# A recurrent, mixture-of-experts, mLSTM and attention stack with feed-forward layers

A Trainium2 kernel in Tile, and a series of changes to it. Each change is traced through the code, then its result is given.

The kernel carries 256 tokens of width 1024 through an RG-LRU block, a 32-expert layer, an mLSTM and an attention block, with feed-forward layers and layer norms between them. `Stream` moves weight chunks by DMA into pool `sp` and `prep_one` splits those not marked `raw` into fp16 high and low halves in pool `hp`, so that `mm3` forms each product from three matmuls. Matmul results go to PSUM through pool `pj` (four slots of one tag) and pool `po` (one slot for each of the tags `po00` to `po11`), and ScalarE and VectorE evacuate them. `ln_t` transposes a normalised token tile through `po` and applies gain and bias, and the `fill` callbacks start the next block's matmuls on it. The body runs under `tc.manual_schedule()`, while Tile assigns slots at first writes and generates the semaphores.

## The inputs

The reference program's inputs, by name, type and shape:

~~~text
x: float32 [1, 256, 1024]
rec_w_in: float32 [1, 1024, 2560]
rec_conv_w: float32 [1, 4, 1280]
rec_conv_b: float32 [1, 1280]
rec_w_r: float32 [1, 16, 80, 80]
rec_b_r: float32 [1, 1280]
rec_w_i: float32 [1, 16, 80, 80]
rec_b_i: float32 [1, 1280]
rec_lambda: float32 [1, 1280]
rec_w_out: float32 [1, 1280, 1024]
att_w_qkv: float32 [0, 1024, 1536]
att_sinks: float32 [0, 16]
att_w_o: float32 [0, 1024, 1024]
moe_w_group: float32 [1, 1024, 4]
moe_b_group: float32 [1, 4]
moe_w_expert: float32 [1, 1024, 32]
moe_b_expert: float32 [1, 32]
moe_w1: float32 [1, 32, 1024, 512]
moe_w3: float32 [1, 32, 1024, 512]
moe_w2: float32 [1, 32, 512, 1024]
ln_g: float32 [1, 2, 1024]
ln_b: float32 [1, 2, 1024]
ffn_w_in_2: float32 [2, 2, 1024, 5632]
ffn_w_out_2: float32 [2, 2, 2816, 1024]
ln_g_2: float32 [2, 3, 1024]
ln_b_2: float32 [2, 3, 1024]
ml_w_in_2: float32 [1, 1024, 3088]
ml_gate_b_2: float32 [1, 16]
ml_norm_g_2: float32 [1, 1024]
ml_w_out_2: float32 [1, 1024, 1024]
at_w_in_2: float32 [1, 1024, 1536]
at_sink_2: float32 [1, 16]
at_w_out_2: float32 [1, 1024, 1024]
~~~

## The kernel

This version passes the check below. Parts that the changes do not touch are left out, as marked.

~~~python
import math
from contextlib import ExitStack
import numpy as np
import concourse.bass as bass
import concourse.tile as tile
from concourse import mybir
F32 = mybir.dt.float32
F16 = mybir.dt.float16
I32 = mybir.dt.int32
AF = mybir.ActivationFunctionType
OP = mybir.AluOpType
AX = mybir.AxisListType.X
P = 128
S = 256
D = 1024
KD = D // P
NT = S // P
D_RNN = 1280
CT = D_RNN // P
BW = 80
N_EXP = 32
CAP = 32
D_EXP = 512
D_FF = 2816
NF = D_FF // P
H = 4
DV = 256
NQ = 16
HD = 64
EPS = 1e-5
ALPHA1 = 2.0 ** 0.25
ALPHA2 = 4.0 ** 0.25
WIN = 128
BIG = 1e30
SW = 256.0
SX = 16.0
SH = 4.0
SY = 4.0
CE = 2048
RAW = 2
GATE_PAIRS = [[kt for kt in range(CT)
# ... lines 42 to 44 left out
N_PAIRS = sum(len(x) for x in GATE_PAIRS)
GATE_M_PER_CHUNK = 5
GATE_COLS = max(sum(len(x) for x in GATE_PAIRS[m:m + GATE_M_PER_CHUNK])
                for m in range(0, CT, GATE_M_PER_CHUNK)) * P
class Stream:
# ... lines 50 to 62 left out
    def add(self, ap, cols, kind, pool="s"):
        self.chunks.append((ap, cols, kind, pool))
        return len(self.chunks) - 1
    def _slot(self, pool, c, dtype):
# ... lines 67 to 72 left out
        if pool == "s":
            return self.spool.tile([P, CE], F32, tag="w", name=f"ws{c}")
        if dtype == F32:
            return self.hpool.tile([P, CE], F32, tag="wp", name=f"wm{c}")
        return self.hpool.tile([P, 2, CE], F16, tag="wp", name=f"wp{c}")
    def _free(self, pool, c):
        for e in self.live[pool]:
            if e[0] == c:
                e[1] = True
# ... lines 82 to 97 left out
    def give(self, name, ap):
        self.given[name] = ap
        self.loads()
    def prep_one(self):
        c = self.prep_at
        if c >= len(self.chunks):
            return False
        ap, cols, kind, pool = self.chunks[c]
        if kind == "raw":
            self.prep_at += 1
            return True
        if c not in self.stage:
            self.loads()
            if c not in self.stage:
                return False
        t = self._slot("h", c, F16)
        if t is None:
            return False
        w = self.stage.pop(c)
        scale = kind
        h = cols // 2
        for a, b in ((0, h), (h, cols)):
            self.nc.scalar.activation(t[:, 0, a:b], w[:, a:b], AF.Copy, scale=scale)
            self.nc.vector.scalar_tensor_tensor(t[:, 1, a:b], w[:, a:b], scale, t[:, 0, a:b],
                                                op0=OP.mult, op1=OP.subtract)
        self.pair[c] = t
        self._free(pool, c)
        self.prep_at += 1
        return True
    def pump(self, n=1):
        self.loads()
        if not self.hold:
            for _ in range(n):
                if self.prep_at >= self.limit or not self.prep_one():
                    break
        self.loads()
    def get(self, c):
        while self.prep_at <= c:
            if not self.prep_one():
                raise RuntimeError(f"chunk {c} cannot be had")
        self.loads()
        if self.chunks[c][2] == "raw":
            return self.stage[c]
        return self.pair[c]
# ... lines 142 to 149 left out
class Build:
    def __init__(self, tc, ins, out, ns=7, nh=7, stages=None):
        self.tc, self.nc, self.i, self.out = tc, tc.nc, ins, out
        self.ns, self.nh = ns, nh
        self.stages = stages
    def mm3(self, ps, w, x, first, last, swap=False):
        mm = self.nc.tensor.matmul
        wh, wl = w
        xh, xl = x
        a = ((wh, xh), (wl, xh), (wh, xl))
        for n, (l, r) in enumerate(a):
            mm(ps, l, r, start=first and n == 0, stop=last and n == 2)
    def run(self):
        with ExitStack() as ctx:
            tc, nc = self.tc, self.nc
            ctx.enter_context(tc.manual_schedule())
            self.cp = ctx.enter_context(tc.tile_pool(name="cp", bufs=1))
            self.act = ctx.enter_context(tc.tile_pool(name="act", bufs=1))
            sp = ctx.enter_context(tc.tile_pool(name="sp", bufs=self.ns))
            hp = ctx.enter_context(tc.tile_pool(name="hp", bufs=self.nh))
            self.pj = ctx.enter_context(tc.tile_pool(name="pj", bufs=4, space=bass.MemoryType.PSUM))
            self.po = ctx.enter_context(tc.tile_pool(name="po", bufs=1, space=bass.MemoryType.PSUM))
# ... lines 172 to 175 left out
    def bank(self, name):
        return self.pj.tile([P, 512], F32, tag="pj", name=name)
# ... lines 178 to 180 left out
        def seq(key, ap, kind):
            self.c[key] = [st.add(ap[n], ap.shape[-1], kind) for n in range(ap.shape[0])]
# ... lines 183 to 215 left out
    def const_tile(self, shape, dtype, name):
        return self.cp.tile(shape, dtype, name=name)
    def consts(self):
        nc, i = self.nc, self.i
        self.st.loads()
        jp = self.const_tile([P, P], I32, "jp")
        nc.gpsimd.iota(jp, pattern=[[1, P]], base=0, channel_multiplier=-1)
        self.ident = self.const_tile([P, P], F32, "ident")
        nc.vector.tensor_scalar(self.ident, jp, 0.0, None, op0=OP.is_equal)
        self.jp = jp
        self.rp = self.const_tile([P, 9, CT], F32, "rp")
        nc.scalar.dma_start(self.rp, i["rec_par"])
        self.lnc = self.const_tile([P, 2, 8, KD], F32, "lnc")
        nc.scalar.dma_start(self.lnc, i["ln_col"])
        self.lns = self.const_tile([P, 2, 8, KD], F32, "lns")
        nc.vector.tensor_scalar(self.lns, self.lnc, SX, None, op0=OP.mult)
        self.mhalf = self.const_tile([P, 1], F32, "mhalf")
        nc.gpsimd.memset(self.mhalf, -0.5)
        self.gb = self.const_tile([64, 2], F32, "gb")
        nc.scalar.dma_start(self.gb, i["ml_gb"])
        self.sk = self.const_tile([P, NQ // 2, 4], F32, "sk")
        self.xa = self.act.tile([P, NT, D], F32, name="xa")
        nc.scalar.dma_start(self.xa, i["x_tok"])
        self.xhl = self.act.tile([P, CE], F32, name="xhl")
        xhl = self.xhl.bitcast(F16).rearrange("p (a k s) -> p a k s", a=2, k=KD)
        self.xh, self.xl = xhl[:, 0], xhl[:, 1]
        self.rr = self.act.tile([P, NT, D], F32, name="rr")
    def ln_rows(self, n):
        t = self.act.tile([P, 2, D], F32, tag="lnr", name=f"lnr{n}")
        self.nc.gpsimd.dma_start(t, self.i["ln_row"][n:n + 1].to_broadcast([P, 2, D]))
        self.lnr = t
    def rstd(self, out, var, eps):
        nc = self.nc
        nc.gpsimd.tensor_scalar_add(out, var, eps)
        nc.gpsimd.tensor_tensor(out, out, self.mhalf.to_broadcast(list(out.shape)), op=OP.pow)
    def ln_a(self, n, tt, src, rc):
        nc = self.nc
        r = self.rr[:, tt]
        mv = self.ln_stats(n, tt, r, [
            lambda h=h: nc.vector.scalar_tensor_tensor(r[:, h * 512:(h + 1) * 512], self.xa[:, tt, h * 512:(h + 1) * 512],
                                                       rc, src[h], op0=OP.mult, op1=OP.add) for h in range(2)])
        return r, mv
    def ln_stats(self, n, tt, r, make):
        nc = self.nc
        stt = self.act.tile([P, 2, 6], F32, tag="bst", bufs=2, name=f"bst{n}_{tt}")
        mv = self.act.tile([P, 3], F32, tag="mv", bufs=2, name=f"mv{n}_{tt}")
# ... lines 262 to 267 left out
    def ln_z(self, z, r, mv, eps):
        self.rstd(mv[:, 2:3], mv[:, 1:2], eps)
        for h in range(2):
            s = slice(h * 512, (h + 1) * 512)
            self.nc.vector.tensor_scalar(z[:, s], r[:, s], mv[:, 0:1], mv[:, 2:3], op0=OP.subtract, op1=OP.mult)
        return z
    def ln_t(self, n, tt, z, split=True, defer=False):
        nc = self.nc
        tab = self.lns if split else self.lnc
        xs = self.act.tile([P, KD, P], F32, tag="xs", bufs=2, name=f"xs{n}_{tt}")
        t0 = tt * P
        ps = [self.po.tile([P, 512], F32, tag=f"po{tt}{h}", name=f"lt{n}_{tt}{h}") for h in range(2)]
        def high(h):
            ks = slice(4 * h, 4 * h + 4)
            nc.scalar.activation(self.xh[:, ks, t0:t0 + P], xs[:, ks, :], AF.Copy)
        for h in range(2):
            for k in range(4):
                kk = 4 * h + k
                nc.tensor.transpose(ps[h][:, k * P:(k + 1) * P], z[:, kk * P:(kk + 1) * P], self.ident)
        for h in range(2):
            for k in range(4):
                kk = 4 * h + k
                src, g, b = ps[h][:, k * P:(k + 1) * P], tab[:, 0, n, kk:kk + 1], tab[:, 1, n, kk:kk + 1]
                if k == 3:
                    nc.scalar.activation(xs[:, kk, :], src, AF.Identity, scale=g, bias=b)
                else:
                    nc.vector.tensor_scalar(xs[:, kk, :], src, g, b, op0=OP.mult, op1=OP.add)
            if split and not defer:
                high(h)
        def lows():
            for h in range(2):
                ks = slice(4 * h, 4 * h + 4)
                nc.vector.tensor_tensor(self.xl[:, ks, t0:t0 + P], xs[:, ks, :], self.xh[:, ks, t0:t0 + P],
                                        op=OP.subtract)
        def both():
            high(0)
            high(1)
            lows()
        if defer:
            return xs, both
        if split:
            lows()
        return xs
    def ln_x(self, tt, z):
        nc = self.nc
        nc.gpsimd.tensor_tensor(self.xa[:, tt], z, self.lnr[:, 0], op=OP.mult)
        nc.gpsimd.tensor_tensor(self.xa[:, tt], self.xa[:, tt], self.lnr[:, 1], op=OP.add)
    def ln_final(self, tt, r, mv, eps):
# ... lines 316 to 320 left out
        for n, s in enumerate(sl):
            nc.vector.scalar_tensor_tensor(r[:, s], r[:, s], mv[:, 2:3], self.lnr[:, 1, s], op0=OP.mult, op1=OP.add)
            (nc.sync, nc.scalar)[n].dma_start(self.out[tt * P:(tt + 1) * P, s], r[:, s])
    def x3(self, k, ts=slice(0, S)):
        return self.xh[:, k, ts], self.xl[:, k, ts]
    def wpair(self, t, a, b):
        return t[:, 0, a:b], t[:, 1, a:b]
    def out_proj(self, n, key, yh, yl, nk, scale, alpha, fill, split=True, final=False, order=None, hooks={}):
        nc, st = self.nc, self.st
        ids = self.c[key]
        lead = min(6, nk - 1)
        po = [[self.po.tile([P, 512], F32, tag=f"po{t}{h}", name=f"po{n}_{t}{h}") for h in range(2)] for t in range(2)]
        used = {}
        def step(t, k):
            c = ids[k // 2]
            w = st.get(c)
            o = (k % 2) * D
            for h in range(2):
                self.mm3(po[t][h], (yh[:, k, t * P:(t + 1) * P], yl[:, k, t * P:(t + 1) * P]),
                         self.wpair(w, o + h * 512, o + h * 512 + 512), k == 0, k == nk - 1)
            used[c] = used.get(c, 0) + 1
            if used[c] == 4:
                st.done(c)
            if t == 0 or used[c] == 4:
                st.pump(2)
        rc, eps = alpha * scale, EPS * scale * scale
        if order is None:
            order = [(0, k) for k in range(lead)]
            for k in range(lead, nk):
                order += [(0, k), (1, k - lead)]
        for m, (t, k) in enumerate(order):
            if m in hooks:
                hooks[m]()
            if m == len(order) - 4:
                st.hold = True
            step(t, k)
        rest = [k for k in range(nk) if (1, k) not in order]
        r0, mv0 = self.ln_a(n, 0, po[0], rc)
        if final:
            self.ln_final(0, r0, mv0, eps)
            for k in rest:
                step(1, k)
            r1, mv1 = self.ln_a(n, 1, po[1], rc)
            self.ln_final(1, r1, mv1, eps)
            return
        z0 = self.ln_z(r0, r0, mv0, eps)
        for k in rest[:-2]:
            step(1, k)
        xs0 = self.ln_t(n, 0, z0, split)
        self.ln_x(0, z0)
        step(1, nk - 2)
        step(1, nk - 1)
        r1, mv1 = self.ln_a(n, 1, po[1], rc)
        z1 = self.ln_z(r1, r1, mv1, eps)
        fill(0, 0, xs0)
        st.hold = False
        st.pump(1)
        xs1 = self.ln_t(n, 1, z1, split)
        self.ln_x(1, z1)
        fill(0, 1, xs0)
        fill(1, 0, xs1)
        fill(1, 1, xs1)
    def rglru(self):
        nc, st, i = self.nc, self.st, self.i
        with ExitStack() as ctx:
            wk = ctx.enter_context(self.tc.tile_pool(name="rg", bufs=2))
            xc = wk.tile([P, CT, S], F32, bufs=1, name="xc")
            aa = wk.tile([P, CT, S], F32, bufs=1, name="aa")
            vv = wk.tile([P, CT, S], F32, bufs=1, name="vv")
            mm_ = wk.tile([P, CT, S], F32, bufs=1, name="mm_")
# ... lines 391 to 415 left out
            g = wk.tile([P, 6, CT], F32, bufs=1, name="rgp")
# ... lines 417 to 424 left out
            xrp = [wk.tile([P, S + 4], F32, bufs=1, name=f"xrp{n}") for n in range(3)]
# ... lines 426 to 429 left out
            def gate(m):
# ... lines 431 to 444 left out
                tr = wk.tile([P, S], F32, name=f"tr{m}", tag="tr")
                ti = wk.tile([P, S], F32, name=f"ti{m}", tag="ti")
# ... lines 447 to 472 left out
            def gelu(m):
                gl[m] = wk.tile([P, S], F32, name=f"gl{m}", tag="tr")
                nc.scalar.activation(gl[m], ps.pop(m)[:, :S], AF.Gelu_apprx_tanh, scale=inv)
            yb = {}
            def mix(m):
                nc.vector.tensor_tensor(vv[:, m], vv[:, m], mm_[:, m], op=OP.mult)
                nc.vector.tensor_tensor_scan(vv[:, m], aa[:, m], vv[:, m], 0.0, op0=OP.mult, op1=OP.add)
                yb[m] = wk.tile([P, S], F32, name=f"yy{m}", tag="ti")
                nc.vector.scalar_tensor_tensor(yb[m], vv[:, m], 0.5 * SY, gl[m], op0=OP.mult, op1=OP.mult)
                nc.scalar.activation(yh[:, m], yb[m], AF.Copy)
            def low(m):
                nc.vector.tensor_tensor(yl[:, m], yb[m], yh[:, m], op=OP.subtract)
# ... lines 485 to 499 left out
            self.xs = {}
            def fill(tt, part, xs):
                self.xs[tt] = xs
                if part == 1:
                    return
                for k in range(KD):
                    nc.tensor.matmul(self.logits[:, tt * 36:tt * 36 + 36], xs[:, k], self.wr[:, k], start=k == 0,
                                     stop=k == KD - 1)
            self.wr = self.act.tile([P, KD, 36], F32, name="wr")
            nc.scalar.dma_start(self.wr, i["moe_r"])
            self.out_proj(0, "rec_out", yh, yl, CT, SY * SW, ALPHA1, fill, split=False)
    def softplus(self, pool, z, shape, name):
        nc = self.nc
        t = [pool.tile(shape, F32, bufs=1, name=f"{name}{n}") for n in range(4)]
        self.log1pexp(t, z)
        nc.vector.scalar_tensor_tensor(t[3], z, 0.0, t[2], op0=OP.max, op1=OP.add)
        return t[3]
    def log1pexp(self, t, z):
        nc = self.nc
        V = nc.vector
# ... lines 520 to 529 left out
    def router_consts(self):
        nc = self.nc
        V = nc.vector
        T = lambda shape, name: self.cp.tile(shape, F32, name=name)
# ... lines 534 to 547 left out
    def router(self, wk):
        nc = self.nc
        T = lambda shape, name: wk.tile(shape, F32, bufs=1, name=name)
        V = nc.vector
        jf, jm, ones = self.jf, self.jm, self.ones
        L = T([P, NT, 36], "L")
        V.tensor_tensor(L, self.logits[:, :72].rearrange("p (t n) -> p t n", t=NT),
                        self.rb[:, None, :].to_broadcast([P, NT, 36]), op=OP.add)
        G = L[:, :, 0:4]
# ... lines 557 to 567 left out
        M = T([P, 3, NT, 32], "M")
        X = T([P, NT, 32], "X")
# ... lines 570 to 587 left out
        R = p[:, 0:64].rearrange("p (t e) -> p t e", t=NT)
# ... lines 589 to 607 left out
        def spill():
# ... lines 609 to 618 left out
            flag = wk.tile([P, 1], I32, bufs=1, name="flag")
# ... lines 620 to 622 left out
    def moe(self, fill):
        nc, st, i = self.nc, self.st, self.i
        V = nc.vector
        with ExitStack() as ctx:
            wk = ctx.enter_context(self.tc.tile_pool(name="mo", bufs=2))
            flat = lambda t: t.rearrange("p a b -> p (a b)")
            acc = wk.tile([P, NT, D], F32, bufs=1, name="acc")
            yb = wk.tile([P, 2, D], F32, bufs=1, name="yb")
            hx = wk.tile([P, 4, D_EXP], F32, bufs=1, name="hx")
            slot, gt, gates, spill = self.router(wk)
            lnr = self.act.tile([P, 2, D], F32, tag="lnr", name="lnrw")
# ... lines 634 to 638 left out
            sq = wk.tile([P, nq, NT, 2], F32, bufs=1, name="sq")
# ... lines 640 to 642 left out
            def select(q):
                oh = wk.tile([P, NT, P], F32, name=f"oh{q}", tag="oh")
                og = wk.tile([P, NT, P], F32, name=f"og{q}", tag="og")
                t2 = wk.tile([P, NT, P], F32, name=f"ot{q}", tag="ot")
# ... lines 647 to 650 left out
                xg = wk.tile([P, KD, P], F32, name=f"xg{q}", tag="xg")
# ... lines 652 to 667 left out
                sT = wk.tile([P, S], F32, name=f"sT{q}", tag="sT")
# ... lines 669 to 696 left out
            def quad_out(q, hT, sT):
                yp = [self.po.tile([P, 512], F32, tag=f"po0{n}", name=f"yp{q}_{n}") for n in range(2)]
                for h in range(2):
                    ws = [st.get(self.c["moe"][q, "w2", h, e]) for e in range(4)]
                    if q == nq - 1 and h == 1:
                        steps = [[(e, k) for e in (0, 1)] for k in (0, 1)] + [[(2, 0)], [(2, 1), (3, 0)], [(3, 1)]]
                    else:
                        steps = [[(e, k) for e in range(4)] for k in range(2)]
                    for step in steps:
                        for n in range(2):
                            for e, k in step:
                                r = slice(e * CAP, (e + 1) * CAP)
                                nc.tensor.matmul(yp[n][r, :], hT[:, 2 * h + k, r],
                                                 ws[e][:, k * D + n * 512:k * D + n * 512 + 512],
                                                 start=h == 0 and k == 0, stop=h == 1 and k == 1)
                    for e in range(4):
                        st.done(self.c["moe"][q, "w2", h, e])
                    st.loads()
                y = yb[:, q % 2]
                for n in range(2):
                    nc.scalar.activation(y[:, n * 512:(n + 1) * 512], yp[n], AF.Copy)
                return y
            def combine_mm(q, y, sT, t, n):
                last = q == nq - 1
                c = self.po.tile([P, 512], F32, tag=f"po{1 - t if last else 1}{n}", name=f"cb{q}_{t}{n}")
                nc.tensor.matmul(c, sT[:, t * P:(t + 1) * P], y[:, n * 512:(n + 1) * 512], start=True, stop=True)
                return c
            def combine_add(c, t, n):
                s = slice(n * 512, (n + 1) * 512)
                V.tensor_tensor(acc[:, t, s], acc[:, t, s], c, op=OP.add)
            def combine(q, y, sT):
                for t in range(NT):
                    for n in range(2):
                        combine_add(combine_mm(q, y, sT, t, n), t, n)
            nxt = select(0)
            prev = None
            for q in range(nq):
                xg, sT = nxt
                hd = quad_in(q, xg)
                if q + 1 < nq:
                    nxt = select(q + 1)
                if prev:
# ... lines 739 to 751 left out
            stt = wk.tile([P, NT, 2, 6], F32, bufs=1, name="mst")
            mv = wk.tile([P, NT, 3], F32, bufs=1, name="mmv")
            def stat(t, n):
                combine_add(c[t, n], t, n)
                V.bn_stats(stt[:, t, n], acc[:, t, n * 512:(n + 1) * 512])
            def agg(t):
                V.bn_aggr(mv[:, t, 0:2], stt[:, t])
                self.rstd(mv[:, t, 2:3], mv[:, t, 1:2], EPS)
            def norm(t):
                for n in range(2):
                    s = slice(n * 512, (n + 1) * 512)
                    V.tensor_scalar(self.rr[:, t, s], acc[:, t, s], mv[:, t, 0:1], mv[:, t, 2:3], op0=OP.subtract,
                                    op1=OP.mult)
            stat(0, 0)
            stat(0, 1)
            agg(0)
            stat(1, 0)
            norm(0)
            stat(1, 1)
            agg(1)
            xs0, split0 = self.ln_t(1, 0, self.rr[:, 0], defer=True)
            norm(1)
            for part in range(RAW):
                fill(0, part, xs0)
            xs1, split1 = self.ln_t(1, 1, self.rr[:, 1], defer=True)
            for t in range(NT):
                self.ln_x(t, self.rr[:, t])
            split0()
            split1()
            for part in range(RAW):
                fill(1, part, xs1)
            st.hold = False
            st.pump(2)
    def overflow(self, wk, acc, hx, yb, gov, flag):
        nc, i = self.nc, self.i
        V = nc.vector
        n = nc.values_load(flag[0:1, 0:1], min_val=0, max_val=2 * S)
        with self.tc.If(n > 0):
            hT = yb[:, 1].rearrange("p (k s) -> p k s", k=4)
            sg = hx[:, 0, 0:S]
            g2 = wk.tile([P, NT, N_EXP], F32, bufs=1, name="ovg")
# ... lines 793 to 819 left out
    def ffn_fill(self, f):
        st = self.st
        self.__dict__.setdefault("jb", {})
        def fill(tt, part, xs):
            for j in range(2 * part, 2 * part + 2):
                w = st.get(self.c["ffn_in", f][j])
                if tt == 0:
                    self.jb[f, j] = self.bank(f"j{f}_{j}")
                for a in range(2):
                    self.ffn_mm(self.jb[f, j], w, a, slice(tt * P, (tt + 1) * P))
                if tt == 1:
                    st.done(self.c["ffn_in", f][j])
                    if j < 3:
                        st.pump(1)
        return fill
    def raw_fill(self, f):
        st = self.st
        self.__dict__.setdefault("jb", {})
        def fill(tt, j, xs):
            c = self.c["ffn_in", f][j]
            w = st.get(c)
            if tt == 0:
                self.jb[f, j] = self.bank(f"j{f}_{j}")
            for a in range(2):
                o = a * S + tt * P
                for k in range(KD):
                    b = (k * 2 + a) * P
                    self.nc.tensor.matmul(self.jb[f, j][:, o:o + P], w[:, b:b + P], xs[:, k], start=k == 0,
                                          stop=k == KD - 1)
            if tt == 1:
                st.done(c)
        return fill
    def ffn_mm(self, p, w, a, ts):
        for k in range(KD):
            o = (k * 2 + a) * P
            self.mm3(p[:, a * S + ts.start:a * S + ts.stop], self.wpair(w, o, o + P), self.x3(k, ts), k == 0,
                     k == KD - 1)
    def ffn(self, f, n, nfill, final=False):
        nc, st = self.nc, self.st
        with ExitStack() as ctx:
            wk = ctx.enter_context(self.tc.tile_pool(name=f"ff{f}", bufs=3))
            self.ln_rows(n)
            hh = wk.tile([P, NF, S], F16, bufs=1, name=f"hh{f}")
            hl = wk.tile([P, NF, S], F16, bufs=1, name=f"hl{f}")
            hv = {}
            def evac(j, p):
                inv = 1.0 / (SX if f == 0 and j < RAW else SX * SW)
                sg = wk.tile([P, S], F32, name=f"sg{f}_{j}", tag="sg")
                nc.scalar.activation(sg, p[:, :S], AF.Silu, scale=inv)
                hv[j] = wk.tile([P, S], F32, name=f"hv{f}_{j}", tag="hv")
# ... lines 870 to 872 left out
            def split(j):
                nc.scalar.activation(hh[:, j], hv[j], AF.Copy)
                nc.vector.tensor_tensor(hl[:, j], hv[j], hh[:, j], op=OP.subtract)
# ... lines 876 to 889 left out
    def ml_fill(self):
        st = self.st
        self.mb = {}
        def fill(tt, part, xs):
            ts = slice(tt * P, (tt + 1) * P)
            if tt == 0:
                for n in (0, 1) if part == 0 else (2, 3):
                    self.mb[n] = self.bank(f"mb{n}")
            if part == 0:
                c = self.c["ml_g"][0]
                w = st.get(c)
                for a in range(2):
                    for k in range(KD):
                        o = (k * 2 + a) * 64
                        self.mm3(self.mb[0][0:64, a * S + tt * P:a * S + (tt + 1) * P], self.wpair(w, o, o + 64),
                                 self.x3(k, ts), k == 0, k == KD - 1)
                if tt == 1:
                    st.done(c)
                    self.ml_gates()
            for m in (0, 1) if part == 0 else (2, 3, 4, 5):
                self.qk_mm(self.mb[1 + m // 2], m, ts, "ml_qk", tt == 1)
        return fill
    def ml_gates(self):
        V = self.nc.vector
        inv = 1.0 / (SX * SW)
        self.gz = self.act.tile([64, S], F32, name="gz")
        self.gi = self.act.tile([64, S], F32, name="gi")
# ... lines 917 to 919 left out
        self.st.hold = True
    def qk_mm(self, p, m, ts, key, last):
        st = self.st
        c = self.c[key][m // 2]
        w = st.get(c)
        b = (m % 2) * S
        for k in range(KD):
            o = ((m % 2) * KD + k) * P
            self.mm3(p[:, b + ts.start:b + ts.stop], self.wpair(w, o, o + P), self.x3(k, ts), k == 0, k == KD - 1)
        if last and m % 2:
            st.done(c)
            st.pump(1)
    def mlstm(self, n, nfill):
        nc, st, i = self.nc, self.st, self.i
        V = nc.vector
        inv = 1.0 / (SX * SW)
        with ExitStack() as ctx:
            wk = ctx.enter_context(self.tc.tile_pool(name="ml", bufs=2))
            self.ln_rows(n)
            one = lambda shape, name, dtype=F32: wk.tile(shape, dtype, bufs=1, name=name)
            ng = one([P, D], "ng")
            nc.gpsimd.dma_start(ng, i["ml_ng"].to_broadcast([P, D]))
            yh = one([P, KD, S], "myh", F16)
            yl = one([P, KD, S], "myl", F16)
            qT = one([P, H, S], "qT")
            kT = one([P, H, S], "kT")
            hiF = one([P, 2, P], "hiF")
            nc.vector.tensor_scalar(hiF[:, 0], self.jp, -0.5, BIG, op0=OP.is_lt, op1=OP.mult)
            nc.vector.tensor_scalar(hiF[:, 1], self.jp, 0.5, BIG, op0=OP.is_gt, op1=OP.mult)
            g = [one([64, S], f"mg{x}") for x in range(5)]
            z, bb = self.gz, self.gi
            lf, gg, mm = g[0], g[3], g[4]
            self.log1pexp([g[1], g[2], lf], z)
            V.scalar_tensor_tensor(lf, z, 0.0, lf, op0=OP.min, op1=OP.subtract)
            ones = one([64, S], "mones")
            nc.gpsimd.memset(ones, 1.0)
            def scan(out, a, b, op0, op1):
                V.tensor_tensor_scan(out[0:32], a[0:32], b[0:32], 0.0, op0=op0, op1=op1)
                V.tensor_tensor_scan(out[32:64, ::-1], a[32:64, ::-1], b[32:64, ::-1], 0.0, op0=op0, op1=op1)
            evac = lambda dst, p, sc: nc.scalar.activation(dst, p.rearrange("p (h s) -> p h s", h=2), AF.Copy, scale=sc)
            ks = inv * (D // (2 * H)) ** -0.5
            evac(qT[:, 0:2], self.mb[1], inv)
            evac(qT[:, 2:4], self.mb[2], inv)
            evac(kT[:, 0:2], self.mb[3], ks)
            st.hold = False
            st.pump(1)
            scan(gg, ones, lf, OP.mult, OP.add)
            V.tensor_tensor(bb, bb, gg, op=OP.subtract)
            scan(mm, bb, bb, OP.max, OP.max)
            V.tensor_tensor(gg, gg, mm, op=OP.add)
            nc.scalar.activation(gg, gg, AF.Exp, scale=-1.0)
            st.pump(1)
            pk = self.bank("mk6")
            for m in (6, 7):
                self.qk_mm(pk, m, slice(0, S), "ml_qk", True)
            evac(kT[:, 2:4], pk, ks)
            def tok_proj(h, j):
                c = self.c["ml_vo"][2 * h + j]
                w = st.get(c)
                p = self.bank(f"vo{h}{j}")
                for t in range(NT):
                    for k in range(KD):
                        self.mm3(p[:, t * DV:(t + 1) * DV], self.x3(k, slice(t * P, (t + 1) * P)),
                                 self.wpair(w, k * DV, (k + 1) * DV), k == 0, k == KD - 1)
                st.done(c)
                st.pump(2)
                return p
            cols = one([P, 4, 64], "cols")
            bc, ec = (lambda t, r: cols[:, t, r:r + 1]), (lambda t, r: cols[:, 2 + t, r:r + 1])
            vE, W, og = {}, {}, {}
            def emit_v(h):
                p = tok_proj(h, 0)
                vE[h] = wk.tile([P, NT, DV + 1], F32, name=f"vE{h}", tag="vE")
                nc.gpsimd.memset(vE[h][:, :, DV:DV + 1], 1.0)
                nc.scalar.activation(vE[h][:, :, 0:DV], p.rearrange("p (t d) -> p t d", t=NT), AF.Copy, scale=inv)
            def emit_w(h):
                pm = self.bank(f"pm{h}")
                for d in range(2):
                    r = 32 * d + h
                    nc.tensor.matmul(pm[:, d * S:(d + 1) * S], self.ident[0:64, r:r + 1].to_broadcast([64, P]), mm,
                                     start=True, stop=True)
                ps = self.bank(f"ps{h}")
                for s in range(NT):
                    nc.tensor.matmul(ps[:, s * S:(s + 1) * S], kT[:, h, s * P:(s + 1) * P], qT[:, h], start=True,
                                     stop=True)
                w = wk.tile([P, 2, 3, P], F32, name=f"W{h}", tag="W")
                W[h] = w
                for d in range(2):
                    r = 32 * d + h
                    b = d * S
                    full = (0, 1) if d == 0 else (1, 0)
                    for t in range(NT):
                        V.scalar_tensor_tensor(w[:, d, t], pm[:, b + t * P:b + (t + 1) * P], bc(t, r), hiF[:, d],
                                               op0=OP.subtract, op1=OP.max)
                    V.tensor_scalar(w[:, d, 2], pm[:, b + full[1] * P:b + (full[1] + 1) * P], bc(full[0], r), 0.0,
                                    op0=OP.subtract, op1=OP.max)
                nc.scalar.activation(w, w, AF.Exp, scale=-1.0)
                for d in range(2):
                    for t in range(NT):
                        V.tensor_tensor(w[:, d, t], w[:, d, t], ps[:, t * S + t * P:t * S + t * P + P], op=OP.mult)
                    s, tt = (0, 1) if d == 0 else (1, 0)
                    V.tensor_tensor(w[:, d, 2], w[:, d, 2], ps[:, s * S + tt * P:s * S + tt * P + P], op=OP.mult)
            def emit_o(h):
                p = tok_proj(h, 1)
                o = wk.tile([P, NT, DV], F32, name=f"og{h}", tag="og")
                nc.scalar.activation(o, p.rearrange("p (t d) -> p t d", t=NT), AF.Tanh, scale=0.5 * inv)
                for t in range(NT):
                    V.scalar_tensor_tensor(o[:, t], o[:, t], 1.0, ng[:, h * DV:(h + 1) * DV], op0=OP.add, op1=OP.mult)
                og[h] = o
            def emit_pv(h, alt=False):
                w, v = W[h], vE[h]
                pv = {}
                for t in range(NT):
                    for d in range(2):
                        if alt:
                            p = self.bank(f"pv{h}{t}{d}")
                        else:
                            p = self.po.tile([P, 512], F32, tag=f"po{t}{d}", name=f"pv{h}{t}{d}")
                        both = (t == 1 and d == 0) or (t == 0 and d == 1)
                        nc.tensor.matmul(p[:, 0:DV + 1], w[:, d, t], v[:, t], start=True, stop=not both)
                        if both:
                            nc.tensor.matmul(p[:, 0:DV + 1], w[:, d, 2], v[:, 1 - t], start=False, stop=True)
                        pv[t, d] = p
                return pv
            def emit_h(h, pv):
                hn = wk.tile([P, NT, DV], F32, name=f"hn{h}", tag="hn")
                st6 = wk.tile([P, NT, 6], F32, name=f"ms{h}", tag="ms")
                mv = wk.tile([P, NT, 2], F32, name=f"mv{h}", tag="mvh")
                rs = wk.tile([P, NT], F32, name=f"rs{h}", tag="rsh")
                dn = wk.tile([P, NT, 2], F32, name=f"dn{h}", tag="dn")
                for t in range(NT):
                    for d in range(2):
                        nc.scalar.activation(dn[:, t, d:d + 1], pv[t, d][:, DV:DV + 1], AF.Abs)
                V.tensor_tensor(dn, dn, cols[:, 2:4, h:h + 33:32], op=OP.max)
                V.reciprocal(dn, dn)
                for t in range(NT):
                    nc.scalar.activation(hn[:, t], pv[t, 0][:, 0:DV], AF.Copy, scale=dn[:, t, 0:1])
                    V.scalar_tensor_tensor(hn[:, t], pv[t, 1][:, 0:DV], dn[:, t, 1:2], hn[:, t], op0=OP.mult, op1=OP.add)
                for t in range(NT):
                    V.bn_stats(st6[:, t], hn[:, t])
                for t in range(NT):
                    V.bn_aggr(mv[:, t], st6[:, t])
                self.rstd(rs, mv[:, :, 1], EPS)
                for t in range(NT):
                    V.scalar_tensor_tensor(hn[:, t], hn[:, t], mv[:, t, 0:1], og[h][:, t], op0=OP.subtract, op1=OP.mult)
                for t in range(NT):
                    V.tensor_scalar(hn[:, t], hn[:, t], rs[:, t:t + 1], None, op0=OP.mult)
                return hn
            def emit_y(h, hn):
                p = self.bank(f"my{h}")
                for k in range(2):
                    for t in range(NT):
                        nc.tensor.transpose(p[:, k * S + t * P:k * S + (t + 1) * P], hn[:, t, k * P:(k + 1) * P],
                                            self.ident)
                pr = p.rearrange("p (k s) -> p k s", k=2)
                s = slice(2 * h, 2 * h + 2)
                nc.scalar.activation(yh[:, s], pr, AF.Copy, scale=0.5 * SY)
                V.scalar_tensor_tensor(yl[:, s], pr, 0.5 * SY, yh[:, s], op0=OP.mult, op1=OP.subtract)
            emit_v(0)
            pc = self.bank("pcols")
            for n_, src in ((0, bb), (2, gg)):
                for t in range(NT):
                    nc.tensor.transpose(pc[:, (n_ + t) * 64:(n_ + t + 1) * 64], src[:, t * P:(t + 1) * P],
                                        self.ident[0:64, 0:64])
            V.tensor_copy(cols, pc[:, 0:256].rearrange("p (a b) -> p a b", a=4))
            emit_w(0)
            emit_o(0)
            hn = None
            for h in range(H - 1):
                emit_v(h + 1)
                emit_w(h + 1)
                emit_o(h + 1)
                pv = emit_pv(h)
                if hn is not None:
                    emit_y(h - 1, hn)
                if h == H - 2:
                    pv3 = emit_pv(h + 1, True)
                hn = emit_h(h, pv)
            hn2, hn = hn, emit_h(H - 1, pv3)
            order = [(0, k) for k in range(4)] + [(1, 0), (1, 1), (0, 4), (0, 5), (0, 6), (0, 7)]
            self.out_proj(n, "ml_out", yh, yl, KD, SY * SW, ALPHA2, nfill, order=order,
                          hooks={4: lambda: emit_y(H - 2, hn2), 8: lambda: emit_y(H - 1, hn)})
    def at_fill(self):
        self.ab = {}
        def fill(tt, part, xs):
            ts = slice(tt * P, (tt + 1) * P)
            for m in range(4 * part, 4 * part + 4):
                if tt == 0 and m % 2 == 0:
                    self.ab[m // 2] = self.bank(f"ab{m}")
                self.qk_mm(self.ab[m // 2], m, ts, "at_qkv", tt == 1)
        return fill
    def attention(self, n, nfill):
        nc, st, i = self.nc, self.st, self.i
        V = nc.vector
        inv = 1.0 / (SX * SW)
        NPR = NQ // 2
        with ExitStack() as ctx:
            wk = ctx.enter_context(self.tc.tile_pool(name="at", bufs=2))
            self.ln_rows(n)
            one = lambda shape, name, dtype=F32: wk.tile(shape, dtype, bufs=1, name=name)
# ... lines 1120 to 1126 left out
            nv = wk.tile([P, 2, 3 * P], F32, tag="abt", name="nv")[:, 0]
# ... lines 1128 to 1131 left out
            V.tensor_tensor(nd, nd, nv, op=OP.add)
            def evac_qk(dst, p, scale):
                nc.scalar.activation(dst, p.rearrange("p (h s) -> p h s", h=2), AF.Copy, scale=scale)
            qs = inv * HD ** -0.5
# ... lines 1136 to 1138 left out
            def q_proj(m2):
                p = self.bank(f"aq{m2}")
                for m in range(2 * m2 + 2, 2 * m2 + 4):
                    self.qk_mm(p, m, slice(0, S), "at_qkv", True)
                evac_qk(qT[:, 2 * m2:2 * m2 + 2], p, qs)
# ... lines 1144 to 1154 left out
            def heads(pr):
                kt, x = divmod(pr, 4)
                return 8 * kt + x, 8 * kt + 4 + x
            E_, R_, PT = {}, {}, {}
            def score(pr):
                kt = pr // 4
                if pr % 2:
                    e = self.act.tile([P, D], F32, tag="xs", bufs=2, name=f"ae{pr}")
# ... lines 1163 to 1165 left out
                sm = wk.tile([P, 6, 4], F32, name=f"asm{pr}", tag="asm", bufs=4)
                bt = wk.tile([P, 2, 3 * P], F32, name=f"abt{pr}", tag="abt")
# ... lines 1168 to 1170 left out
                for a in range(2):
                    ps[a] = self.po.tile([P, 512], F32, tag=f"po{pr % 2}{a}", name=f"asc{pr}{a}")
# ... lines 1173 to 1192 left out
            DG = {}
            def diag(pr):
# ... lines 1195 to 1197 left out
                dg = wk.tile([P, 4, P], F32, name=f"adg{pr}", tag="adg")
# ... lines 1199 to 1201 left out
            def turn(pr):
                e, dg = E_.pop(pr), DG.pop(pr)
                for a in range(2):
# ... lines 1205 to 1209 left out
                    x = wk.tile([P, NT, S], F32, name=f"apT{pr}{a}", tag="apT", bufs=4)
                    nc.scalar.activation(x, p.rearrange("p (s t) -> p s t", s=NT), AF.Copy)
                    PT[pr, a] = x
            AO = {}
# ... lines 1214 to 1223 left out
            def low(pr):
                V.scalar_tensor_tensor(ol[:, pr], AO.pop(pr)[:, :S], SY, oh[:, pr], op0=OP.mult, op1=OP.subtract)
# ... lines 1226 to 1267 left out
def tiles(w, cols=P):
    k, m = w.shape
    return w.reshape(k // P, P, m // cols, cols).transpose(2, 1, 0, 3)
def pack2(t):
    n, p, k, c = t.shape
    return t.reshape(n // 2, 2, p, k, c).transpose(0, 2, 1, 3, 4).reshape(n // 2, p, 2 * k * c)
def rows2(w):
    k, m = w.shape
    return w.reshape(k // (2 * P), 2, P, m).transpose(0, 2, 1, 3).reshape(k // (2 * P), P, 2 * m)
def cols_of(v):
    return v.reshape(-1, P).T
def layout(x, rec_w_in, rec_conv_w, rec_conv_b, rec_w_r, rec_b_r, rec_w_i, rec_b_i, rec_lambda, rec_w_out,
# ... lines 1280 to 1318 left out
    o["ln_row"] = gb.transpose(1, 0, 2)
    wi = np.asarray(ffn_w_in_2).reshape(4, KD, P, 2, NF, P)
    o["ffn_in"] = wi.transpose(0, 4, 2, 1, 3, 5).reshape(4, NF, P, CE)
    o["ffn_out"] = np.stack([rows2(w) for w in np.asarray(ffn_w_out_2).reshape(4, D_FF, D)])
    w = np.asarray(ml_w_in_2)[0]
    nqk = D // 2
    o["ml_qk"] = pack2(tiles(w[:, :2 * nqk]))
    v, og = tiles(w[:, 2 * nqk:2 * nqk + D], DV), tiles(w[:, 2 * nqk + D:2 * nqk + 2 * D], DV)
    o["ml_vo"] = np.stack([v, og], 1).reshape(2 * H, P, CE)
    wg = w[:, 2 * nqk + 2 * D:].reshape(KD, P, 4, H)
    gw = np.zeros((P, KD, 2, 64), f)
    gbias = np.zeros((64, 2), f)
    bias = np.asarray(ml_gate_b_2)[0].reshape(4, H)
    for d in range(2):
        for a, src in ((0, 2 * d + 1), (1, 2 * d)):
            gw[:, :, a, 32 * d:32 * d + H] = wg[:, :, src].transpose(1, 0, 2)
            gbias[32 * d:32 * d + H, a] = bias[src]
    o["ml_g"] = gw.reshape(1, P, KD * 2 * 64)
    o["ml_gb"] = gbias
    o["ml_ng"] = np.asarray(ml_norm_g_2)[0][None]
    o["ml_out"] = rows2(np.asarray(ml_w_out_2)[0])
    w = np.asarray(at_w_in_2)[0]
    order = [hd for pr in range(NQ // 2) for hd in (8 * (pr // 4) + pr % 4, 8 * (pr // 4) + 4 + pr % 4)]
    wq = w[:, :D].reshape(D, NQ, HD)[:, order].reshape(D, D)
    wk, wv = w[:, D:D + S], w[:, D + S:]
    qkv = np.concatenate([pack2(tiles(wk)), pack2(tiles(wq)), tiles(wv, S).reshape(1, P, CE)])
    o["at_qkv"] = qkv
    o["at_out"] = rows2(np.asarray(at_w_out_2)[0].reshape(NQ, HD, D)[order].reshape(D, D))
    sk = np.asarray(at_sink_2)[0][order].reshape(NQ // 2, 1, 2)
    o["at_sink"] = np.broadcast_to(sk, (NQ // 2, 2, 2)).reshape(1, NQ // 2, 4)
    return {n: np.ascontiguousarray(v) for n, v in o.items()}
def kernel(**inputs):
    import concourse.bacc as bacc
    from concourse.bass_utils import run_bass_kernel_spmd
    arrays = layout(**inputs)
    nc = bacc.Bacc("TRN2", target_bir_lowering=False, num_devices=1)
    ins = {n: nc.dram_tensor("in_" + n, a.shape, mybir.dt.from_np(a.dtype), kind="ExternalInput").ap()
           for n, a in arrays.items()}
    out = nc.dram_tensor("out_0_dram", (S, D), F32, kind="ExternalOutput").ap()
# ... lines 1358 to 1362 left out
~~~

## The check

Each version is built for the chip and then run in the instruction-level simulator with its race detector on. The run must end, and the outputs must be finite and agree with the reference within bounds. A version can fail by a data race (a PSUM bank conflict among them), a semaphore race, a deadlock, NaN or inf, wrong values, a read of memory that it has not written, or a refusal by the build. The simulator fills memory that was never written with NaN and refuses most reads of bytes that still belong to an earlier tile. Tile gives a tile its slot at its first write; tiles of one tag take their slots in the order in which the code first writes them, while other ready work may be reordered; a deadlock over slots is found when the kernel is built.

## Change 1, to the kernel above

~~~diff
--- before.py
+++ after.py
@@ -1011,9 +1011,9 @@
                     for t in range(NT):
                         V.scalar_tensor_tensor(w[:, d, t], pm[:, b + t * P:b + (t + 1) * P], bc(t, r), hiF[:, d],
                                                op0=OP.subtract, op1=OP.max)
-                    V.tensor_scalar(w[:, d, 2], pm[:, b + full[1] * P:b + (full[1] + 1) * P], bc(full[0], r), 0.0,
-                                    op0=OP.subtract, op1=OP.max)
-                nc.scalar.activation(w, w, AF.Exp, scale=-1.0)
+                    nc.scalar.activation(w[:, d, 2], pm[:, b + full[1] * P:b + (full[1] + 1) * P], AF.Exp,
+                                         bias=bc(full[0], r), scale=-1.0)
+                nc.scalar.activation(w[:, :, 0:2], w[:, :, 0:2], AF.Exp, scale=-1.0)
                 for d in range(2):
                     for t in range(NT):
                         V.tensor_tensor(w[:, d, t], w[:, d, t], ps[:, t * S + t * P:t * S + t * P + P], op=OP.mult)
~~~

The off-diagonal tile `w[:, d, 2]` in `emit_w` is now computed by one ScalarE `Exp` with `bc(full[0], r)` as bias, without the clamp at zero, and the later `Exp` covers `w[:, :, 0:2]`. Two things are to be checked: whether the exponent `bc(full[0], r)` minus `pm` stays at or below zero up to rounding, and whether every part of `w` is exponentiated exactly once.

`scan(mm, bb, bb, OP.max, OP.max)` runs rows 0:32 forward and rows 32:64 over `::-1`. `bc(t, r)` reads `cols`, the transpose of that same `bb`, and `pm` repeats row `r = 32 * d + h` of `mm` through a one-hot column of `self.ident`. For d = 0, `full` is `(0, 1)`: the bias covers tokens 0–127 and `pm` covers columns 128–255, where the forward maximum already includes all those tokens. For d = 1, `full` is `(1, 0)`, and the reversed maximum at columns 0–127 includes tokens 128–255. The exponent is at most zero up to rounding, so the removed clamp had nothing to cut.

The Trainium skill, "ScalarE: Activation LUTs", gives `func(scale * in + bias)`, so `scale=-1.0` yields exp(bc − pm) with the right sign. `w` has 2 × 3 blocks. The loop exponentiates block 2 for both values of `d`, and the later call on `w[:, :, 0:2]` takes the other four. All six are exponentiated once before `ps` multiplies them.

Verdict: it passes the check.

Result: the version passed the check.

## Change 2, to the kernel above

~~~diff
--- before.py
+++ after.py
@@ -288,7 +288,7 @@
             for k in range(4):
                 kk = 4 * h + k
                 src, g, b = ps[h][:, k * P:(k + 1) * P], tab[:, 0, n, kk:kk + 1], tab[:, 1, n, kk:kk + 1]
-                if k == 3:
+                if k == 3 or defer and k == 1:
                     nc.scalar.activation(xs[:, kk, :], src, AF.Identity, scale=g, bias=b)
                 else:
                     nc.vector.tensor_scalar(xs[:, kk, :], src, g, b, op0=OP.mult, op1=OP.add)
@@ -717,8 +717,10 @@
                     nc.scalar.activation(y[:, n * 512:(n + 1) * 512], yp[n], AF.Copy)
                 return y
             def combine_mm(q, y, sT, t, n):
-                last = q == nq - 1
-                c = self.po.tile([P, 512], F32, tag=f"po{1 - t if last else 1}{n}", name=f"cb{q}_{t}{n}")
+                if q == nq - 1 and t == 1:
+                    c = self.bank(f"cb{q}_{t}{n}")
+                else:
+                    c = self.po.tile([P, 512], F32, tag=f"po1{n}", name=f"cb{q}_{t}{n}")
                 nc.tensor.matmul(c, sT[:, t * P:(t + 1) * P], y[:, n * 512:(n + 1) * 512], start=True, stop=True)
                 return c
             def combine_add(c, t, n):
@@ -767,13 +769,14 @@
             agg(0)
             stat(1, 0)
             norm(0)
+            xs0, split0 = self.ln_t(1, 0, self.rr[:, 0], defer=True)
             stat(1, 1)
             agg(1)
-            xs0, split0 = self.ln_t(1, 0, self.rr[:, 0], defer=True)
             norm(1)
-            for part in range(RAW):
+            fill(0, 0, xs0)
+            xs1, split1 = self.ln_t(1, 1, self.rr[:, 1], defer=True)
+            for part in range(1, RAW):
                 fill(0, part, xs0)
-            xs1, split1 = self.ln_t(1, 1, self.rr[:, 1], defer=True)
             for t in range(NT):
                 self.ln_x(t, self.rr[:, t])
             split0()
@@ -969,6 +972,7 @@
             V.tensor_tensor(gg, gg, mm, op=OP.add)
             nc.scalar.activation(gg, gg, AF.Exp, scale=-1.0)
             st.pump(1)
+            st.hold = True
             pk = self.bank("mk6")
             for m in (6, 7):
                 self.qk_mm(pk, m, slice(0, S), "ml_qk", True)
@@ -1072,9 +1076,11 @@
                         nc.tensor.transpose(p[:, k * S + t * P:k * S + (t + 1) * P], hn[:, t, k * P:(k + 1) * P],
                                             self.ident)
                 pr = p.rearrange("p (k s) -> p k s", k=2)
-                s = slice(2 * h, 2 * h + 2)
-                nc.scalar.activation(yh[:, s], pr, AF.Copy, scale=0.5 * SY)
-                V.scalar_tensor_tensor(yl[:, s], pr, 0.5 * SY, yh[:, s], op0=OP.mult, op1=OP.subtract)
+                for k in range(2):
+                    kk = 2 * h + k
+                    nc.scalar.activation(yh[:, kk], pr[:, k], AF.Copy, scale=ng[:, kk:kk + 1])
+                    V.scalar_tensor_tensor(yl[:, kk], pr[:, k], ng[:, kk:kk + 1], yh[:, kk], op0=OP.mult,
+                                           op1=OP.subtract)
             emit_v(0)
             pc = self.bank("pcols")
             for n_, src in ((0, bb), (2, gg)):
@@ -1083,6 +1089,7 @@
                                         self.ident[0:64, 0:64])
             V.tensor_copy(cols, pc[:, 0:256].rearrange("p (a b) -> p a b", a=4))
             emit_w(0)
+            st.hold = False
             emit_o(0)
             hn = None
             for h in range(H - 1):
~~~

The end of `moe` is reordered with the last `combine_mm` tiles moved to `self.bank`, an `ln_t` step goes to ScalarE, `st.hold` spans `emit_w(0)`, and `emit_y` scales by `ng`. Two things are to be checked: whether `ng[:, kk:kk+1]` holds the factor that `emit_y` must still apply, and whether each `po` and `pj` slot's last reader precedes its next writer.

`ng` is still `one([P, D], "ng")`, filled from `i["ml_ng"].to_broadcast([P, D])`, so every partition holds all 1024 gains in channel order. `ng[:, kk:kk + 1]` with kk from 0 to 7 is the gain of channel kk, one number repeated on all partitions. After the transpose in `emit_y`, partition p of block kk is channel kk·128 + p, so the column is not that channel's gain. `emit_o` has also applied the gain already: `og` is (tanh + 1) times `ng[:, h * DV:(h + 1) * DV]`. What `emit_y` still owed was 0.5 * `SY` = 2, which turns tanh + 1 into the sigmoid and sets the scale that `out_proj` assumes with `SY * SW`. Now `yh` plus `yl` carries an unrelated gain where 2 belongs.

In `moe`, `po00` and `po01` last held `yp`, copied out in `quad_out`. `po10` and `po11` are read by `stat(0, 0)` and `stat(0, 1)` before `ln_t(1, 1)`, and the two `pj` tiles by `stat(1, 0)` and `stat(1, 1)` before the fills. The slots hold; the mLSTM branch enters the residual sum at the wrong size.

Verdict: it gives wrong values.

Result: the version gave wrong values.

~~~text
output 0 (1, 256, 1024): relative error 1.825e-01 (under 2e-2 is asked for); farthest at (0, 182, 842): 1.5412412881851196 for 0.6743876338005066
~~~

## Change 3, to the kernel above

~~~diff
--- before.py
+++ after.py
@@ -717,8 +717,10 @@
                     nc.scalar.activation(y[:, n * 512:(n + 1) * 512], yp[n], AF.Copy)
                 return y
             def combine_mm(q, y, sT, t, n):
-                last = q == nq - 1
-                c = self.po.tile([P, 512], F32, tag=f"po{1 - t if last else 1}{n}", name=f"cb{q}_{t}{n}")
+                if q == nq - 1 and t == 1:
+                    c = self.bank(f"cb{q}_{t}{n}")
+                else:
+                    c = self.po.tile([P, 512], F32, tag=f"po1{n}", name=f"cb{q}_{t}{n}")
                 nc.tensor.matmul(c, sT[:, t * P:(t + 1) * P], y[:, n * 512:(n + 1) * 512], start=True, stop=True)
                 return c
             def combine_add(c, t, n):
@@ -767,13 +769,14 @@
             agg(0)
             stat(1, 0)
             norm(0)
+            xs0, split0 = self.ln_t(1, 0, self.rr[:, 0], defer=True)
             stat(1, 1)
             agg(1)
-            xs0, split0 = self.ln_t(1, 0, self.rr[:, 0], defer=True)
             norm(1)
-            for part in range(RAW):
+            fill(0, 0, xs0)
+            xs1, split1 = self.ln_t(1, 1, self.rr[:, 1], defer=True)
+            for part in range(1, RAW):
                 fill(0, part, xs0)
-            xs1, split1 = self.ln_t(1, 1, self.rr[:, 1], defer=True)
             for t in range(NT):
                 self.ln_x(t, self.rr[:, t])
             split0()
~~~

The last quad's `combine_mm` for `t == 1` now writes a `pj` bank, and both `ln_t` calls in `moe` move earlier, around `stat(1, 1)` and the fills. Two things are to be checked: whether the four `pj` slots serve the `cb` tiles and the `raw_fill` banks without a circular wait, and whether the earlier tiles of the `po` tags are read before `ln_t` writes there.

Pool `pj` has `bufs=4`. The last quad's t = 1 tiles take two slots, and `combine_add` inside `stat(1, 0)` and `stat(1, 1)` reads them on VectorE, needing as data only `acc` and the finished matmuls. Both calls stand before `fill(0, 0, xs0)`. `raw_fill` asks for a bank only when `tt == 0`, one for each of `RAW` = 2 chunks, and the `tt == 1` calls reuse `self.jb[f, j]`. Two and two make four, and no reader of a `cb` tile waits for a `jb` bank, so no circle forms.

`ln_t(1, 0)` writes `po00` and `po01`, whose previous tiles are the last `yp` pair, copied to `y` in `quad_out` before the combine matmuls read `y`. `stat(1, 1)`, now behind this `ln_t`, reads a `pj` bank and holds neither slot. `rr[:, 0]` is complete from `norm(0)`. `ln_t(1, 1)` writes `po10` and `po11`, whose t = 0 tiles `stat(0, 0)` and `stat(0, 1)` have read, and it follows `norm(1)`.

Verdict: it passes the check.

Result: the version passed the check.

## Change 4, on top of change 3

~~~diff
--- before.py
+++ after.py
@@ -288,7 +288,7 @@
             for k in range(4):
                 kk = 4 * h + k
                 src, g, b = ps[h][:, k * P:(k + 1) * P], tab[:, 0, n, kk:kk + 1], tab[:, 1, n, kk:kk + 1]
-                if k == 3:
+                if k == 3 or defer and k == 1:
                     nc.scalar.activation(xs[:, kk, :], src, AF.Identity, scale=g, bias=b)
                 else:
                     nc.vector.tensor_scalar(xs[:, kk, :], src, g, b, op0=OP.mult, op1=OP.add)
@@ -769,14 +769,13 @@
             agg(0)
             stat(1, 0)
             norm(0)
-            xs0, split0 = self.ln_t(1, 0, self.rr[:, 0], defer=True)
             stat(1, 1)
             agg(1)
+            xs0, split0 = self.ln_t(1, 0, self.rr[:, 0], defer=True)
             norm(1)
-            fill(0, 0, xs0)
+            for part in range(RAW):
+                fill(0, part, xs0)
             xs1, split1 = self.ln_t(1, 1, self.rr[:, 1], defer=True)
-            for part in range(1, RAW):
-                fill(0, part, xs0)
             for t in range(NT):
                 self.ln_x(t, self.rr[:, t])
             split0()
~~~

The end of `moe` returns to calling `ln_t(1, 0)` after `agg(1)` and `ln_t(1, 1)` after all fills of `xs0`, and deferred `ln_t` calls put `k == 1` on ScalarE. Two things are to be checked: whether the `pj` slots of the `cb` tiles are released before `raw_fill` needs them, and whether the `Identity` activation at `k == 1` gives the same `xs` as `tensor_scalar`.

The last quad's t = 1 `cb` tiles occupy two of the four `pj` slots. Their readers are the `combine_add` calls in `stat(1, 0)` and `stat(1, 1)`, which write `acc` on VectorE and depend on no `jb` bank. Both now precede `ln_t(1, 0)` and all of `for part in range(RAW)`. That loop requests two banks, one per j at `tt == 0`, and the `tt == 1` fills reuse them. The `cb` tiles are therefore read out before the fills, and even side by side the four tiles would fit.

In `ln_t`, `defer` is set in the printed code only by the two calls in `moe`, and `k == 3 or defer and k == 1` sends kk = 1, 3, 5, 7 to ScalarE and the even kk to VectorE, into separate slices of `xs`. `Identity` forms scale·in + bias with `scale=g, bias=b`; `tensor_scalar` forms `src` times g plus b from the same `self.lns` columns. The two agree up to fp32 rounding. Both engines read one bank of `ps[h]`, as they already did at `k == 3`, and Tile serialises same-bank accesses of two engines within one tile.

Verdict: it passes the check.

Result: the version passed the check.
